# A change to a kernel

A Trainium2 kernel in Tile. Each change is traced through the code before it is run; then its result is given, and at the end why.

## The inputs

From the reference program:

~~~python
D_MODEL = 2048
BATCH = 1
SEQ = 512
DEPTH = 1
MEM_LEN = 256
NORM_EPS = 1e-6
DA_HEADS = 8
DA_QK_DIM = 64
DA_V_DIM = 2 * DA_QK_DIM
DA_WIDTH = DA_HEADS * DA_V_DIM
Q_BLOCK = 128
HG_HEADS = 8
HG_DK = 128
HG_DV = 128
HG_WIDTH = HG_HEADS * HG_DV
HG_CHUNK = 64
MIX_WIDTH = DA_WIDTH + HG_WIDTH
DA_Q_COLS = DA_HEADS * 2 * DA_QK_DIM
DA_K_COLS = DA_HEADS * 2 * DA_QK_DIM
DA_V_COLS = DA_WIDTH
HG_KEY_COLS = HG_HEADS * HG_DK
HG_VAL_COLS = HG_HEADS * HG_DV
IN_SIZES = (DA_Q_COLS, DA_K_COLS, DA_V_COLS, HG_KEY_COLS, HG_KEY_COLS, HG_VAL_COLS, HG_VAL_COLS)
IN_COLS = sum(IN_SIZES)
IN_SPLITS = tuple(int(v) for v in np.cumsum(IN_SIZES)[:-1])
REL_BUCKETS = 32
REL_MAX_DIST = 128
CX_HEADS = 4
CX_HEAD_DIM = 128
CX_WIDTH = CX_HEADS * CX_HEAD_DIM
FFN_HIDDEN = ((8 * D_MODEL // 3 + 255) // 256) * 256
kernel_name = "hymba_style_diffattn_hgrn2_hybrid"
_drawn_inputs = setup_inputs
def setup_inputs(seed: int = 0) -> dict:
    key = jax.random.key(seed)
    ks = jax.random.split(key, 24)
    def w(k, shape, fan_in):
        return jax.random.normal(k, shape, jnp.float32) * fan_in ** -0.5
    def gain(k, shape):
        return 1.0 + 0.02 * jax.random.normal(k, shape, jnp.float32)
    return {
        "x": jax.random.normal(ks[0], (BATCH, SEQ, D_MODEL), jnp.float32),
        "mem": jax.random.normal(ks[1], (BATCH, MEM_LEN, D_MODEL), jnp.float32),
        "w_in": w(ks[2], (DEPTH, D_MODEL, IN_COLS), D_MODEL),
        "w_out": w(ks[3], (DEPTH, MIX_WIDTH, D_MODEL), MIX_WIDTH),
        "w_cq": w(ks[4], (DEPTH, D_MODEL, CX_WIDTH), D_MODEL),
        "w_ckv": w(ks[5], (DEPTH, D_MODEL, 2 * CX_WIDTH), D_MODEL),
        "w_co": w(ks[6], (DEPTH, CX_WIDTH, D_MODEL), CX_WIDTH),
        "w_ffn_in": w(ks[7], (DEPTH, D_MODEL, 2 * FFN_HIDDEN), D_MODEL),
        "w_ffn_out": w(ks[8], (DEPTH, FFN_HIDDEN, D_MODEL), FFN_HIDDEN),
        "mix_pre_g": gain(ks[9], (DEPTH, D_MODEL)),
        "mix_post_g": gain(ks[10], (DEPTH, D_MODEL)),
        "cross_pre_g": gain(ks[11], (DEPTH, D_MODEL)),
        "cross_post_g": gain(ks[12], (DEPTH, D_MODEL)),
        "mem_norm_g": gain(ks[13], (DEPTH, D_MODEL)),
        "ffn_pre_g": gain(ks[14], (DEPTH, D_MODEL)),
        "ffn_post_g": gain(ks[15], (DEPTH, D_MODEL)),
        "da_subln_g": gain(ks[16], (DEPTH, DA_V_DIM)),
        "hg_onorm_g": gain(ks[17], (DEPTH, HG_DV)),
        "lambda_q1": 0.1 * jax.random.normal(ks[18], (DEPTH, DA_QK_DIM), jnp.float32),
        "lambda_k1": 0.1 * jax.random.normal(ks[19], (DEPTH, DA_QK_DIM), jnp.float32),
        "lambda_q2": 0.1 * jax.random.normal(ks[20], (DEPTH, DA_QK_DIM), jnp.float32),
        "lambda_k2": 0.1 * jax.random.normal(ks[21], (DEPTH, DA_QK_DIM), jnp.float32),
        "hg_lb_logits": 0.5 * jax.random.normal(ks[22], (DEPTH, HG_KEY_COLS), jnp.float32),
        "rel_bias": 0.1 * jax.random.normal(ks[23], (REL_BUCKETS, DA_HEADS), jnp.float32),
    }
def setup_inputs(seed=0):
    import zlib
    import numpy as np
    out = dict(_drawn_inputs(seed))
    spreads = {}
    factors = {'mix_post_g': 3.597,
     'cross_pre_g': 4.543,
     'cross_post_g': 13.967,
     'mem_norm_g': 2.948,
     'ffn_pre_g': 10.896,
     'ffn_post_g': 22.075,
     'da_subln_g': 4.352,
     'hg_onorm_g': 6.153}
    for name, (base, spread) in spreads.items():
        noise = np.random.default_rng([zlib.crc32(name.encode()), seed]).standard_normal(out[name].shape)
        drawn = base * np.exp(spread * noise) if base else spread * noise
        out[name] = __import__('jax').numpy.asarray(drawn.astype(out[name].dtype))
    for name, factor in factors.items():
        out[name] = (out[name] * factor).astype(out[name].dtype)
    return out
~~~

## The kernel

This version passes the check below. Parts that the changes do not touch are left out, as marked.

~~~python
import itertools
import math
from contextlib import ExitStack
import numpy as np
import concourse.bass as bass
import concourse.tile as tile
from concourse import mybir
from concourse.masks import make_identity
F32 = mybir.dt.float32
F32R = mybir.dt.float32r
U8 = mybir.dt.uint8
I8 = mybir.dt.int8
U32 = mybir.dt.uint32
AF = mybir.ActivationFunctionType
ALU = mybir.AluOpType
AX = mybir.AxisListType
PSUM = bass.MemoryType.PSUM
DRAM = bass.MemoryType.DRAM
P = 128
S = 512
D = 2048
NT = S // P
NK = D // P
NH = 8
MEM = 256
CXH = 4
FH = 5632
NHID = FH // P
EPS = 1e-6
LAM_INIT = 0.8 - 0.6 * math.exp(-0.0)
DA_SCALE = 64 ** -0.5
CX_SCALE = 128 ** -0.5
NEG = -1e30
FLOOR = 2.0 ** -60
LN_FLOOR = 60.0 * math.log(2.0)
LEVELS = (64, 32, 16, 8, 4, 2)
HS = LEVELS + (1,)
R_QDA, R_KDA, R_VDA, R_F, R_QHG, R_I, R_G = (1024 * i for i in range(7))
C_HGON, C_DASUB, C_LB, C_LAM = 0, 1, 2, 10
NCOL = 10
G_MIXPRE, G_CXPRE, G_MEM, G_FFNPRE = range(4)
G_MIXPOST, G_CXPOST, G_FFNPOST = range(3)
CHUNK = [tuple(512 * c + P * j for j in range(4)) for c in range(4)]
NCH = FH // 512
OUT_GROUPS = (range(0, 3), range(3, 7), range(7, 11))
def unit_plan():
    plan = []
    def a_form(w, col):
        plan.extend(("A", w, (col,), u) for u in range(2))
    def b_form(w, cols, kts):
        kts = tuple(kts)
        plan.extend(("B", w, tuple(cols), kts[i:i + 2]) for i in range(0, len(kts), 2))
# ... lines 53 to 90 left out
def pack_quads(w):
    out = np.zeros((NCH, 4, 4, P, 2, 512), np.float32)
    for c in range(NCH):
        for b in range(4):
            col = (b % 2) * FH + 512 * c
            blk = w[1024 * (b // 2):1024 * (b // 2 + 1), col:col + 512]
            out[c, b] = blk.reshape(4, 2, P, 512).transpose(0, 2, 1, 3)
    return out.reshape(NCH, 4, 4, P, 1024)
def pack_out(w):
    v = w.reshape(NCH, 2, 2, P, 2, 2, 512)
    return np.ascontiguousarray(v.transpose(0, 4, 1, 5, 3, 2, 6)).reshape(NCH, 2, 4, P, 1024)
# ... lines 102 to 116 left out
def level_masks():
    p = np.arange(P)[:, None]
    out = []
    for H in HS:
        n = np.repeat(np.arange(P // (2 * H)), H)
        m = [(p // (2 * H) == n) & ((p // H) % 2 == d) for d in range(2)]
        out.extend(m)
    return np.concatenate(out, axis=1).astype(np.float32)
class Build:
    LA = 2
    def __init__(self, tc, io, plan):
        self.tc, self.nc, self.io, self.plan = tc, tc.nc, io, plan
        self.pos = 0
        self.loaded = 0
        self.ready = {}
        self.hid = {}
        self.sums = {}
        self.dest = {}
        self.ahead = 60
        self.raw = {}
    def _load(self, i):
        if i < len(self.plan) and i not in self.raw:
            t = self.wraw.tile([P, 1024], F32, tag="raw", name=f"raw{i}")
            for sl in self.parts(i):
                self.nc.sync.dma_start(t[:, sl], self.io["w"][i][:, sl])
            self.raw[i] = t
    @staticmethod
    def parts(i):
        return (slice(0, 512), slice(512, 1024)) if i == 0 else (slice(0, 1024),)
    def _split(self, i):
        if i < len(self.plan) and i not in self.ready:
# ... lines 148 to 153 left out
            else:
                hi = self.wsp.tile([P, 1024], F32R, tag="hi", name=f"hi{i}")
                lo = self.wsp.tile([P, 1024], F32R, tag="lo", name=f"lo{i}")
# ... lines 157 to 165 left out
    def unit(self, want):
        i = self.pos
        assert self.plan[i] == want, (i, self.plan[i], want)
        self.pos += 1
        for j in range(i, i + self.LA + 1):
            self._split(j)
        for j in range(i + self.LA + 1, i + self.LA + 3):
            self._load(j)
        return self.ready.pop(i)
    def mm3(self, out, ah, al, bh, bl, start, stop, on=False):
        mm = self.nc.tensor.matmul
        mm(out, ah, bh, start=start, stop=False, skip_group_check=on)
        mm(out, ah, bl, start=False, stop=False, skip_group_check=on)
        mm(out, al, bh, start=False, stop=stop, skip_group_check=on)
    def a_form(self, w, col, hTh, hTl, n=S, t0=0, tick=None):
        ps = self.psA.tile([P, 512], F32, tag="a", name="psa")
# ... lines 182 to 193 left out
    def b_form(self, w, cols, kts, xT, ntok=NT, tok0=0, tick=None, us=None):
        ps = [self.psA.tile([P, 512], F32, tag="a", name="psb4") for _ in range(ntok)]
# ... lines 196 to 213 left out
    def psb(self, name="psb"):
        return self.psB.tile([P, 512], F32, tag="b", name=name)
    def rsqrt_mean(self, ss, n, cols=1, out=None):
        v = self.small.tile([P, 4], F32, tag="rs", name="rs")
        self.nc.vector.tensor_scalar(v[:, :cols], ss, 1.0 / n, EPS, op0=ALU.mult, op1=ALU.add)
        r = self.small.tile([P, 4], F32, tag="rr", name="rr") if out is None else out
        self.nc.gpsimd.tensor_tensor(r[:, :cols], v[:, :cols], self.mhalf[:, :cols], op=ALU.pow)
        return r
    def to_hT(self, t, rows, gain, hTh, hTl, js, pool):
        nc = self.nc
        for j in js:
            ps = self.psb("pst")
            for k in range(4):
                nc.tensor.transpose(ps[:, k * P:(k + 1) * P], rows[j][:, k * P:(k + 1) * P], self.ident)
            for k in range(4):
                self.gain_split(ps[:, k * P:(k + 1) * P], gain, 4 * j + k, hTh[j][:, k, t * P:(t + 1) * P],
                                hTl[j][:, k, t * P:(t + 1) * P])
    def ht_tiles(self, n=S):
        h = [self.ht.tile([P, 4, 512], F32R, tag=f"h{j}", name=f"hTh{j}") for j in range(4)]
        l = [self.ht.tile([P, 4, 512], F32R, tag=f"l{j}", name=f"hTl{j}") for j in range(4)]
        return h, l
    def gain(self, pool, row):
        g = pool.tile([P, D], F32, tag="g", name=f"gain{row}")
        self.nc.sync.dma_start(g, self.io["gains"][row:row + 1, :].broadcast_to([P, D]))
        return g
    def load_rows(self, pool, src, t, tag="x"):
        out = []
        for c in range(4):
            x = pool.tile([P, 512], F32, tag=tag, name="xr")
            self.nc.sync.dma_start(x, src[t * P:(t + 1) * P, 512 * c:512 * c + 512])
            out.append(x)
        return out
    def long_row(self, pool, src, t):
        x = pool.tile([P, 1, D], F32, tag="long", name="long", bufs=4)
        self.nc.sync.dma_start(x[:, 0, :], src[t * P:(t + 1) * P, :])
        return [x[:, 0, :]]
    def square(self, x, ss, c, pool):
        junk = pool.tile(list(x.shape), F32, tag="junk", name="junk", bufs=1)
        self.nc.scalar.activation(junk, x, AF.Square, accum_out=ss[:, c:c + 1])
    def row_rstd(self, rows, pool, out=None, ss=None):
        nc = self.nc
        if ss is None:
            ss = self.small.tile([P, 4], F32, tag="ss", name="ss")
            for c, row in enumerate(rows):
                self.square(row, ss, c, pool)
            ss = ss[:, :len(rows)]
        st = self.small.tile([P, 1], F32, tag="st", name="st")
        nc.vector.reduce_sum(st, ss, axis=AX.X)
        return self.rsqrt_mean(st, D, out=out)[:, 0:1]
    def gain_split(self, x, gain, kt, dh, dl):
        g = self.gcols[:, gain * NK + kt:gain * NK + kt + 1]
        self.nc.scalar.mul(dh, x, g)
        self.nc.vector.scalar_tensor_tensor(dl, x, g, dh.bitcast(F32), op0=ALU.mult, op1=ALU.subtract)
    def owed(self, t, rows, rn, pool):
        nc = self.nc
        r = self.row_rstd(rows, pool, rn[0][:, t:t + 1])
        yield
        dg = self.diagp.tile([P, P], F32, tag="diag", name="diag")
        nc.vector.tensor_scalar(dg, self.ident, r, None, op0=ALU.mult)
        ps = self.psb("psn")
        nc.tensor.matmul(ps[:, :P], self.ones, dg, start=True, stop=True)
        nc.scalar.copy(rn[1][:, t * P:(t + 1) * P], ps[:, :P])
        yield
    def pre_norm(self, t, rows, gain, hT, rn, pool):
        self.to_hT(t, rows, gain, *hT, range(2), pool)
        yield
        self.to_hT(t, rows, gain, *hT, range(2, 4), pool)
        yield
        yield from self.owed(t, rows, rn, pool)
    def gained(self, t, c, row, g, pool):
        if t not in self.sums:
            self.sums[t] = self.small.tile([P, 4], F32, tag="sums", name="sums")
        self.square(row, self.sums[t], c, pool)
        self.nc.vector.tensor_mul(row, row, g[:, 512 * c:512 * c + 512])
    def gained_from(self, t, c, row, ps, g, pool):
        if t not in self.sums:
            self.sums[t] = self.small.tile([P, 4], F32, tag="sums", name="sums")
        with self.tc.high_priority(self.ahead):
            self.square(ps, self.sums[t], c, pool)
            self.nc.vector.tensor_mul(row, ps, g[:, 512 * c:512 * c + 512])
    def post_norm(self, t, rows, res, pool, dst):
        nc = self.nc
        xr = self.load_rows(pool, res, t) if pool is not None else res
        r = self.row_rstd(None, None, ss=self.sums.pop(t))
        yield
        for c in range(4):
            nc.vector.scalar_tensor_tensor(rows[c], rows[c], r, xr[c], op0=ALU.mult, op1=ALU.add)
            nc.sync.dma_start(dst[t * P:(t + 1) * P, 512 * c:512 * c + 512], rows[c])
    def chains(self, ts, rows, gpre, res, dst, hT, pool):
        def one(t):
            yield from self.post_norm(t, rows[t], res, pool, dst)
            yield
            yield from self.pre_norm(t, rows[t], gpre, hT, self.rn, pool)
        return self.in_turn(*(one(t) for t in ts))
    @staticmethod
    def ticker(gen, n=1, every=1):
        calls = itertools.count()
        def tick():
            if next(calls) % every == 0:
                for _ in range(n):
                    next(gen, None)
        return tick
    def constants(self, const, c1, scr):
        nc, io = self.nc, self.io
        cols = const.tile([P, NCOL], F32, name="cols")
        nc.sync.dma_start(cols, io["cols"])
        self.g_on = cols[:, C_HGON:C_HGON + 1]
        self.g_da = const.tile([P, 1], F32, name="g_da")
        nc.vector.tensor_scalar(self.g_da, cols[:, C_DASUB:C_DASUB + 1], 1.0 - LAM_INIT, None, op0=ALU.mult)
        lg = cols[:, C_LB:C_LB + NH]
        mx = scr.tile([P, NH], F32, name="lbmx")
        nc.vector.tensor_copy(mx, lg)
        ex = scr.tile([P, NH], F32, name="lbex")
        nc.vector.tensor_sub(ex, lg, mx)
        nc.scalar.activation(ex, ex, AF.Exp)
        rc = scr.tile([P, NH], F32, name="lbrc")
        nc.vector.reciprocal(rc, ex)
        p0 = scr.tile([P, NH], F32, name="lbp")
        nc.vector.tensor_mul(p0, ex, rc)
        self.lb = const.tile([P, NH], F32, name="lb")
        nc.vector.tensor_sub(self.lb, p0, p0)
        self.lb1 = const.tile([P, NH], F32, name="lb1")
        nc.vector.tensor_scalar(self.lb1, self.lb, -1.0, 1.0, op0=ALU.mult, op1=ALU.add)
        lam = scr.tile([P, 4, 64], F32, name="lamv")
        nc.sync.dma_start(lam, io["lams"].unsqueeze(0).broadcast_to([P, 4, 64]))
        lp = scr.tile([P, 2, 64], F32, name="lamp")
        nc.vector.tensor_mul(lp, lam[:, 0:4:2, :], lam[:, 1:4:2, :])
        ls = scr.tile([P, 2], F32, name="lams")
        nc.vector.reduce_sum(ls, lp, axis=AX.X)
        nc.scalar.activation(ls, ls, AF.Exp)
        self.nlam = const.tile([P, 1], F32, name="nlam")
        nc.vector.tensor_sub(self.nlam, ls[:, 1:2], ls[:, 0:1])
        nc.vector.tensor_scalar(self.nlam, self.nlam, 1.0, -LAM_INIT, op0=ALU.mult, op1=ALU.add)
        masks = c1.tile([P, P * len(HS)], U8, name="masks")
        for i in range(2):
            n = min(512, masks.shape[-1] - 512 * i)
            mf = self.acc.tile([P, 512], F32, tag="acc", name="mf")
# ... lines 351 to 353 left out
    def bias_rows(self, scr, dram):
        nc, io = self.nc, self.io
        rb = scr.tile([33, NH], F32, name="rb")
        nc.vector.memset(rb[32:33, :], 1.0)
        nc.sync.dma_start(rb[0:32, :], io["rel_bias"])
        oh = self.acc.tile([P, 512], F32, tag="acc", name="oh")[:33, :384]
# ... lines 360 to 362 left out
        rt = self.acc.tile([P, 512], F32, tag="acc", name="rt")[:NH, :384]
        nc.vector.tensor_copy(rt, ps[:NH, :384])
        self.rdram = dram.tile([NH, P, 384], F32, name="rdram")
        one = dram.tile([NH, 384], F32, name="rone")
        nc.scalar.dma_start(one, rt)
        nc.scalar.dma_start(self.rdram.rearrange("h p u -> p h u"), one.unsqueeze(0).broadcast_to([P, NH, 384]))
    def start(self, const, c1, scr, xs, dram):
        nc, io = self.nc, self.io
        self.gcols = const.tile([P, 4 * NK], F32, name="gcols")
        nc.sync.dma_start(self.gcols, io["gcols"])
        nc.scalar.preload_act_table_set("natural_log_exp_and_others")
        self.ident = const.tile([P, P], F32, name="ident")
        make_identity(nc, self.ident)
        self.mhalf = const.tile([P, 4], F32, name="mhalf")
        nc.gpsimd.memset(self.mhalf, -0.5)
        self.ones = const.tile([P, P], F32, name="ones")
        nc.gpsimd.memset(self.ones, 1.0)
        self.rn = const.tile([P, NT], F32, name="rcol"), const.tile([P, S], F32, name="rrow")
        self.nr = const.tile([P, NT], F32, name="nrcol")
        hTh, hTl = self.hT = self.ht_tiles()
        xT = []
        def load(u, part=slice(0, 2)):
            if u < NK // 2:
                if u == len(xT):
                    xT.append(xs.tile([P, 2, S], F32, tag="xT", name="xT", bufs=4))
                nc.sync.dma_start(xT[u][:, part, :], io["xT"][u][:, part, :])
# ... lines 389 to 394 left out
        ps = [self.psA.tile([P, 512], F32, tag="a", name="psv") for _ in range(NT)]
# ... lines 396 to 414 left out
        for t in range(NT):
            for _ in norms[t]:
                pass
            v = self.vip.tile([P, 512], F32, tag="vi", name="vi")
# ... lines 419 to 421 left out
    def projections(self, h, hTh, hTl, tick):
        nc, at, R = self.nc, self.at, self.rn[1]
        if h % 2 == 0 and h:
# ... lines 425 to 429 left out
            for t in range(NT):
                v = self.vip.tile([P, 512], F32, tag="vi", name="vi")
# ... lines 432 to 435 left out
        z = at.tile([P, 2, S], F32, tag="z", name="z")
# ... lines 437 to 441 left out
        HALF = (slice(0, 64), slice(64, 128))
        qs = at.tile([P, 2, S], F32R, tag="qda", name="qda")
        ps = self.a_form("w_in", R_QDA + h * P, hTh, hTl, tick=tick)
        y = self.acc.tile([P, S], F32, tag="acc", name="qy")
# ... lines 446 to 449 left out
        ks = at.tile([P, 2, S], F32R, tag="kda", name="kda")
        kl = at.tile([P, 2, S], F32R, tag="kdl", name="kdl")
        ps = self.a_form("w_in", R_KDA + h * P, hTh, hTl, tick=tick)
        y = self.acc.tile([P, S], F32, tag="acc", name="ky")
# ... lines 454 to 460 left out
        qh = at.tile([P, S], F32, tag="qhg", name="qhg", bufs=2)
# ... lines 462 to 465 left out
    def store_cat(self, h, which, make):
        nc = self.nc
        if h < NH - 1:
            c = self.acc.tile([P, 512], F32, tag="acc", name=f"cat{h}{which}")
            make(c)
            self.cat[(h, which)] = c
        else:
            c = self.at.tile([P, 512], F32, tag="M", name=f"cat{h}{which}")
            make(c)
            dh, dl = self.cat_dst(h, which)
            nc.scalar.copy(dh, c)
            nc.vector.tensor_sub(dl, c, dh.bitcast(F32))
    @staticmethod
    def in_turn(*gens):
        gens = list(gens)
        while gens:
            for g in list(gens):
                if next(g, "end") == "end":
                    gens.remove(g)
            yield
    def diff_attention(self, h, r):
        nc, at, small, vv = self.nc, self.at, self.small, r["v"]
        T = at.tile([P, 256], F32, tag="T", name="T")
# ... lines 489 to 492 left out
        oda = at.tile([P, NT, P], F32, tag="o", name="oda")
        sm = small.tile([P, 2, NT], F32, tag="sm", name="sm")
        ssd = small.tile([P, NT], F32, tag="ssd", name="ssd")
        for qt in range(NT):
# ... lines 497 to 499 left out
            for m in range(2):
# ... lines 501 to 504 left out
                nm = small.tile([P, 1], F32, tag="nm", name="nm")
                nc.vector.reduce_max(nm, ps[:, :w], axis=AX.X, negate=True)
                p = at.tile([P, 512], F32, tag="p", name="p", bufs=3)
# ... lines 508 to 513 left out
            cf = small.tile([P, 1], F32, tag="cf", name="cf")
# ... lines 515 to 521 left out
            aT = at.tile([P, 512], F32, tag="aT", name="aT")
# ... lines 523 to 530 left out
        r0 = small.tile([P, NT], F32, tag="r0", name="r0")
# ... lines 532 to 546 left out
    def recurrence(self, h, r):
        nc, at, small = self.nc, self.at, self.small
        z, qh, ii = r["z"], r["qh"], r["i"]
        A = at.tile([P, 2, S], F32, tag="A", name="A")
# ... lines 551 to 559 left out
        kk = at.tile([P, S], F32, tag="kk", name="kk")
        nc.vector.tensor_scalar(kk, f, -1.0, 1.0, op0=ALU.mult, op1=ALU.add)
        yield
        b = at.tile([P, S], F32, tag="b", name="b")
        lf = at.tile([P, S], F32, tag="M", name="lf")
        nc.vector.tensor_scalar(lf, f, FLOOR, None, op0=ALU.max)
        nc.scalar.activation(lf, lf, AF.Ln)
        zm = at.tile([P, S], F32, tag="M", name="zm")
# ... lines 568 to 573 left out
        AT = at.tile([P, NT, P], F32, tag="AT", name="AT")
        nc.gpsimd.memset(AT, 0.0)
        qk = at.tile([P, S], F32, tag="M", name="qk")
        nc.gpsimd.tensor_mul(qk, qh, kk)
        def tl(x, H):
            return x.rearrange("p (n two h) -> p n two h", two=2, h=H)
        def view(x, o, *dims):
            return bass.AP(x.tensor, x.offset + o, [list(x.ap[0])] + [list(d) for d in dims])
        def halves(M, H, first):
            return view(M, P if first else H, (2 * H, S // (2 * H)), (1, H))
        def add_level(H, M):
            ps = self.psb("psl")
            for t in range(0, NT, 2):
                nc.tensor.matmul(ps[:, 64 * t:64 * t + P], M[:, (t + 1) * P:(t + 2) * P],
                                 view(M, t * P + H, (2 * P - H, 2), (2 * H, 64 // H), (1, H)), start=True, stop=True)
            for t in range(0, NT, 2):
                shape = lambda x: x.rearrange("p (d n h) -> p d n h", d=2, h=H)
                nc.vector.copy_predicated(view(AT, t * P + H, (P - H, 2), (2 * H, 64 // H), (1, H)),
                                          shape(self.masks[H]), shape(ps[:, 64 * t:64 * t + P]))
        yield
        for H in LEVELS:
            M = at.tile([P, S + P], F32, tag="M", name="M")
# ... lines 596 to 605 left out
            if H == LEVELS[0]:
                M1 = at.tile([P, S + P], F32, tag="M", name="M1")
# ... lines 608 to 613 left out
                dg = small.tile([P, NT], F32, tag="dg", name="dg")
# ... lines 615 to 617 left out
        kd = at.tile([P, S], F32, tag="M", name="kd")
# ... lines 619 to 625 left out
        kdT = at.tile([P, S], F32, tag="M", name="kdT")
        nc.scalar.copy(kdT[:, :3 * P], pst[:, :3 * P])
        eb = at.tile([P, S], F32, tag="qe", name="eb")
# ... lines 629 to 634 left out
        St = at.tile([P, 3, P], F32, tag="S", name="St")
# ... lines 636 to 648 left out
        og = at.tile([P, NT, P], F32, tag="og", name="og")
        ssg = small.tile([P, NT], F32, tag="ssd", name="ssg")
# ... lines 651 to 669 left out
    def run(self):
        with ExitStack() as st:
            tc = self.tc
            pool = lambda name, bufs=1, **k: st.enter_context(tc.tile_pool(name=name, bufs=bufs, **k))
# ... lines 674 to 680 left out
            self.acc = self.right.enter_context(tc.tile_pool(name="acc", bufs=16, side="right"))
            self.wraw = self.right.enter_context(tc.tile_pool(name="wraw", bufs=3, side="right"))
# ... lines 683 to 685 left out
            self.x1d = dram.tile([S, D], F32, name="x1d")
            self.x2d = dram.tile([S, D], F32, name="x2d")
            self.od = dram.tile([8, 2, NCH, P, 512], F32, name="od")
            with tc.tile_pool(name="c1", bufs=1) as c1, tc.tile_pool(name="vi", bufs=8) as self.vip:
                with tc.tile_pool(name="scr", bufs=1) as scr, tc.tile_pool(name="xs", bufs=2) as xs:
                    self.start(const, c1, scr, xs, dram)
                with tc.tile_pool(name="at", bufs=1) as at:
# ... lines 693 to 711 left out
        def ct(i, t):
            while todo and 2 * todo[0][0] + todo[0][1] < i + 5:
                h, w = todo.pop(0)
                dh, dl = self.cat_dst(h, w)
                c = self.cat.pop((h, w))
                with self.tc.high_priority(self.ahead):
                    nc.scalar.copy(dh, c)
                    nc.vector.tensor_sub(dl, c, dh.bitcast(F32))
            return cth[i // 4][:, i % 4, t * P:(t + 1) * P], ctl[i // 4][:, i % 4, t * P:(t + 1) * P]
# ... lines 721 to 724 left out
        for _ in bg:
            pass
    def out_pass(self, chunks, n, tick, g=None, pool=None):
        nc = self.nc
        for c in chunks:
            ps = self.b_form("w_out", CHUNK[c], self.pairs[:n], self.ct, tick=tick)
            for t in range(NT):
                a = self.acc.tile([P, 512], F32, tag="acc", name="mixed")
                if g is None:
                    nc.scalar.copy(a, ps[t])
                else:
                    self.gained_from(t, c, a, ps[t], g, pool)
                self.rows[t][c] = a
    def mem_norm(self, hT, rn, pool):
        for k in range(0, NK, 2):
            x = pool.tile([P, 2, MEM], F32, tag="x", name="memT")
            self.nc.sync.dma_start(x, self.io["memT"][k // 2])
            for a in range(2):
                h, l = (v[(k + a) // 4][:, (k + a) % 4, :] for v in hT)
                self.gain_split(x[:, a, :], G_MEM, k + a, h, l)
            yield
        for t in range(MEM // P):
            yield from self.owed(t, self.load_rows(pool, self.io["mem"], t), rn, pool)
    def cross(self):
        nc, tc, io = self.nc, self.tc, self.io
        with ExitStack() as st, self.right as rt:
            pool = lambda name, bufs=1: st.enter_context(tc.tile_pool(name=name, bufs=bufs))
            side = lambda name, bufs: rt.enter_context(tc.tile_pool(name=name, bufs=bufs, side="right"))
            af1 = pool("af1")
            cst = st.enter_context(ExitStack())
            cx = cst.enter_context(tc.tile_pool(name="cx", bufs=1))
            kT = [cx.tile([P, MEM], F32, name=f"ckT{h}") for h in range(CXH)]
            vm = [cx.tile([P, 512], F32, name=f"cv{m}") for m in range(2)]
            rm = cx.tile([P, 2], F32, name="rmcol"), cx.tile([P, MEM], F32, name="rmrow")
            gp = side("gp", 1)
            xp = side("xp", 5)
            with tc.tile_pool(name="mp", bufs=1) as mp:
                mh = [mp.tile([P, 4, MEM], F32R, name=f"mh{j}") for j in range(4)]
                ml = [mp.tile([P, 4, MEM], F32R, name=f"ml{j}") for j in range(4)]
# ... lines 764 to 773 left out
                for half in range(2):
                    for c in range(2):
# ... lines 776 to 779 left out
                        for i in range(2):
                            r = self.rows[2 * half + i][c]
                            with tc.high_priority(300):
                                nc.vector.tensor_add(r, r, ps[i])
                            self.gained(2 * half + i, c, r, gpost, xp)
# ... lines 785 to 797 left out
            ca = cst.enter_context(tc.tile_pool(name="ca", bufs=1))
            oTh = [ca.tile([P, S], F32R, name=f"coh{h}") for h in range(CXH)]
            oTl = [ca.tile([P, S], F32R, name=f"col{h}") for h in range(CXH)]
            def attend(h, qx):
                pT = ca.tile([P, 2, S], F32, tag="pT", name="pT")
                pp = []
                for u in range(2):
# ... lines 805 to 808 left out
                    nm = self.small.tile([P, 2], F32, tag="cnm", name="nm")
                    nc.vector.reduce_max(nm, ps, axis=AX.X, negate=True)
                    p = ca.tile([P, 2, MEM], F32, tag="cp", name="cp", bufs=2)
                    sm = self.small.tile([P, 2], F32, tag="csm", name="csm")
# ... lines 813 to 815 left out
                    rc = self.small.tile([P, 2], F32, tag="crc", name="crc")
                    nc.vector.reciprocal(rc, sm)
                    for i in range(2):
                        nc.vector.tensor_scalar(p[:, i, :], p[:, i, :], rc[:, i:i + 1], None, op0=ALU.mult)
                    pp.append(p)
                yield
# ... lines 822 to 836 left out
            for h in range(CXH):
# ... lines 838 to 840 left out
                qx = ca.tile([P, S], F32, tag="qx", name="qx", bufs=2)
                nc.vector.scalar_tensor_tensor(qx, ps, CX_SCALE, self.rn[1], op0=ALU.mult, op1=ALU.mult)
                bg = attend(h, qx)
            gpost = self.gain(gp, G_CXPOST)
            ox = lambda i, t: (oTh[i][:, t * P:(t + 1) * P], oTl[i][:, t * P:(t + 1) * P])
            rows = [[self.acc.tile([P, 512], F32, tag="acc", name="co") for _ in range(4)] for _ in range(NT)]
            keep = [self.ht.tile([P, 2, 1024], F32R, tag=tag, name="wco") for tag in ("h2", "l2", "h3", "l3")]
# ... lines 848 to 851 left out
            ps = [[self.psA.tile([P, 512], F32, tag="a", name="pswo") for _ in range(2)] for _ in range(2)]
            def co(c, kt, hi, lo):
                for t in range(2):
                    self.mm3(ps[c][t], *ox(kt, t), hi, lo, kt == 0, kt == CXH - 1)
                    tick()
# ... lines 857 to 877 left out
            a11, a12 = (af1.tile([P, 8, 256], F32, name=n) for n in ("a11", "a12"))
            def first_half():
                yield from self.in_turn(*(self.operand_rows(t, rows[t], (a11, a12), xp) for t in range(2)))
                yield from self.operand(1, a11, self.ht, ("h0", "l0"))
                yield from self.operand(2, a12, self.ht, ("h1", "l1"))
            bg = first_half()
            for c in (2, 3, 0, 1):
# ... lines 885 to 891 left out
            af2 = st.enter_context(tc.tile_pool(name="af2", bufs=1, reuse_waits="tile"))
            a21, a22, x1 = (af2.tile([P, 8, 256], F32, name=n) for n in ("a21", "a22", "x1"))
            flat = lambda x: x.rearrange("p k t -> p (k t)")
            def second_half():
                yield from self.in_turn(*(self.operand_rows(t, rows[t], (a21, a22), xp) for t in (2, 3)))
                nc.vector.tensor_sub(flat(x1), flat(a22), flat(a21))
                yield from self.operand(5, x1, self.ht, ("h2", "l2"))
                nc.vector.scalar_tensor_tensor(flat(x1), flat(a11), -1.0, flat(x1), op0=ALU.mult, op1=ALU.subtract)
                yield from self.operand(6, x1, self.ht, ("h3", "l3"))
            bg = second_half()
            tick = self.ticker(bg)
            self.bank = {}
            self.early = []
            for c in range(2):
                cols = tuple(range(512 * c, 512 * c + 512, P))
                for p, k0 in ((1, 0), (2, NK // 2)):
                    self.banks(p)
                    for g in range(4):
                        hi, lo = self.unit(("B", "w_ffn_in", cols, (k0 + 2 * g, k0 + 2 * g + 1)))
                        self.product(p, g, hi, lo, tick)
                self.early.append(dict(self.bank))
            for _ in bg:
                pass
            rt.close()
            self.aside = ExitStack()
            self.a2 = self.aside.enter_context(tc.tile_pool(name="a2", bufs=1, side="right", reuse_waits="tile"))
            nc.vector.scalar_tensor_tensor(flat(a12), flat(x1), -1.0, flat(a12), op0=ALU.mult, op1=ALU.subtract)
            nc.vector.tensor_sub(flat(a21), flat(a11), flat(a21))
            for p, x in ((3, a12), (7, a21), (4, a22)):
                for _ in self.operand(p, x, self.a2, (f"h{p}", f"l{p}")):
                    pass
    def operand_rows(self, t, rows, halves, pool):
# ... lines 924 to 927 left out
        for j in range(4):
# ... lines 929 to 931 left out
            for k in range(4):
# ... lines 933 to 935 left out
                if k % 2:
                    nc.vector.tensor_scalar(dst, ps[:, k * P:(k + 1) * P], g, None, op0=ALU.mult)
                else:
                    nc.scalar.mul(dst, ps[:, k * P:(k + 1) * P], g)
            yield
        r = self.row_rstd(rows, pool, self.rn[0][:, t:t + 1])
        nc.vector.tensor_scalar(self.nr[:, t:t + 1], r, -1.0, None, op0=ALU.mult)
        yield
    def operand(self, p, x, pool, tags):
        hi, lo = (pool.tile([P, 8, 256], F32R, tag=tag, name=f"a{p}{tag[0]}") for tag in tags)
        self.A[p] = hi, lo
        for sl in (slice(0, 4), slice(4, 8)):
            self.nc.scalar.copy(hi[:, sl, :], x[:, sl, :])
            self.nc.vector.tensor_sub(lo[:, sl, :], x[:, sl, :], hi[:, sl, :].bitcast(F32))
            yield
    CHAIN = {1: "y", 6: "y", 7: "y", 4: "y", 5: "z", 3: "z", 2: "w"}
    def banks(self, p, last=False):
        which = self.CHAIN[p]
        if last and p == 4:
            self.bank["v"] = [self.psb("psv") for _ in range(2)]
        elif p in (1, 5, 2):
            if which == "y":
                self.bank[which] = [self.psA.tile([P, 512], F32, tag="a", name="psy") for _ in range(2)]
            else:
                self.bank[which] = [self.psb(f"ps{which}") for _ in range(2)]
        return self.bank[which]
    def product(self, p, g, hi, lo, tick=None, n=4, tiles=(0, 1), alone=False):
        bank = self.bank["v" if alone else self.CHAIN[p]]
        ah, al = self.A[p]
        order = [(a, i) for a in range(2) for i in tiles]
        if g == n - 1:
            order = [(a, i) for i in tiles for a in range(2)]
        for a, i in order:
            j = 2 * g + a
            sl = slice(512 * a, 512 * a + 512)
            self.mm3(bank[i], ah[:, j, i * P:(i + 1) * P], al[:, j, i * P:(i + 1) * P], hi[:, sl], lo[:, sl],
                     j == 0 and (alone or p in (1, 5, 2)), j == 2 * n - 1, not alone and p in (6, 7, 4, 3))
            if tick:
                tick()
    SLOT = {1: "0", 2: "1", 5: "2", 6: "3"}
    @staticmethod
    def sequence(n, early, last):
        run = lambda p: [(p, g) for g in range(n)]
        both = [(6, 0)]
        for g in range(1, n):
            both += [(6, g), (3, g - 1)]
        both.append((3, n - 1))
        if early:
            return run(5) + both + run(7) + run(4)
        return run(1) + (run(2) + run(5) + both + run(7) if last else run(5) + both + run(7) + run(2)) + run(4)
    def ffn(self):
        nc, tc, io = self.nc, self.tc, self.io
        NEED = {1: 0, 5: 1, 6: 3, 2: 2}
        rounds = [("in", c, 0, 4) for c in range(NCH)]
        rounds += [("out", gr, cp, len(OUT_GROUPS[gr])) for gr in range(len(OUT_GROUPS)) for cp in range(2)]
        with ExitStack() as st:
            pool = lambda name, bufs=1: st.enter_context(tc.tile_pool(name=name, bufs=bufs, reuse_waits="tile"))
            stage = pool("stage", 16)
            rawp = pool("rawq", 12)
            steps, loads = [], []
            for r, (kind, c, cp, n) in enumerate(rounds):
                for p, g in self.sequence(n, r < 2, r == len(rounds) - 1):
                    need = [NEED[p]] if p in NEED else []
                    if r < 2:
                        need = {5: [0, 1], 4: [2]}.get(p, need)
                    elif r == len(rounds) - 1 and p == 4:
                        need = [2]
                    for b in need:
                        loads.append(io["wq"][c, b, g] if kind == "in" else io["wo"][OUT_GROUPS[c][g], cp, b])
                    steps.append((r, p, g, len(loads)))
            tiles, kept, got, done = [], {}, [0], [0]
            ready, later = [], []
            end = len(rounds) - 1
            def buf():
                return stage.tile([P, 512], F32, tag="st", name="st")
            def load_to(n):
                while len(tiles) < min(n, len(loads)):
                    x = rawp.tile([P, 1024], F32, tag="r", name="q")
                    nc.sync.dma_start(x, loads[len(tiles)])
                    tiles.append(x)
            def take():
                load_to(got[0] + 1)
                x, tiles[got[0]] = tiles[got[0]], None
                got[0] += 1
                return x
            def split(x):
                hi = self.wsp.tile([P, 1024], F32R, tag="hi", name="qh")
                lo = self.wsp.tile([P, 1024], F32R, tag="lo", name="ql")
                nc.scalar.copy(hi, x)
                nc.vector.tensor_sub(lo, x, hi.bitcast(F32))
                ready.append((hi, lo))
            def prep(n):
# ... lines 1028 to 1032 left out
                with tc.high_priority(self.ahead):
                    if p == 1 or (p == 5 and r < 2):
                        kept[0, g] = take()
                    if p == 1:
# ... lines 1037 to 1051 left out
                    elif p == 2:
                        y = take()
                        split(y)
                        if r < end:
                            add(kept[0, g], y)
                    else:
                        x = kept.pop((0, g))
                        if r < 2 or r == end:
                            add(x, take())
                        split(x)
            def step(n):
# ... lines 1063 to 1069 left out
                if r == end and p == 4:
                    last.append(ready.pop(0))
                    if g == units - 1:
                        for i in range(2):
                            for k, w in enumerate(last):
                                self.product(p, k, *w, n=units, tiles=(i,), alone=True)
                else:
                    self.product(p, g, *ready.pop(0), n=units)
            tmp, last = {}, []
            def keep(name, which):
                tmp[name] = [buf() for _ in range(2)]
                for i in range(2):
                    nc.scalar.copy(tmp[name][i], self.bank[which][i])
            def begin(c):
                self.bank = self.early[c]
                with tc.high_priority(self.ahead):
                    keep(f"s1{c}", "y")
                    add_to(f"s1{c}", "w")
            def add_to(name, which):
                for i in range(2):
                    nc.vector.tensor_add(tmp[name][i], tmp[name][i], self.bank[which][i])
            def finish(half, gate, up):
                pst = [self.psb("psh") for _ in range(2)]
                for i in range(2):
                    t = 2 * half + i
                    s = buf() if half else gate[i]
                    nc.scalar.activation(s, gate[i], AF.Silu, scale=self.rn[0][:, t:t + 1])
                    nc.vector.scalar_tensor_tensor(up[i], up[i], self.nr[:, t:t + 1], s, op0=ALU.mult, op1=ALU.mult)
                    for q in range(4):
                        nc.tensor.transpose(pst[q // 2][:, 256 * (q % 2) + P * i:256 * (q % 2) + P * (i + 1)],
# ... lines 1100 to 1106 left out
            def put(p, c, x):
                hi = stage.tile([P, 512], F32R, tag="st", name="oh")
                lo = stage.tile([P, 512], F32R, tag="st", name="ol")
                nc.scalar.copy(hi, x)
                nc.vector.tensor_sub(lo, x, hi.bitcast(F32))
                nc.scalar.dma_start(self.od[p, 0, c], hi.bitcast(F32))
                nc.scalar.dma_start(self.od[p, 1, c], lo.bitcast(F32))
            def operands(c, half):
                if half == 0:
# ... lines 1116 to 1118 left out
                    return
                (a11, a12), (a21, a22) = tmp["a1"], tmp["a2"]
                x = buf()
                nc.vector.tensor_sub(x, a22, a21)
                put(5, c, x)
                yield
                put(4, c, a22)
                yield
                nc.vector.scalar_tensor_tensor(x, a11, -1.0, x, op0=ALU.mult, op1=ALU.subtract)
                put(6, c, x)
                yield
                nc.vector.scalar_tensor_tensor(a12, x, -1.0, a12, op0=ALU.mult, op1=ALU.subtract)
                put(3, c, a12)
                yield
                nc.vector.tensor_sub(a21, a11, a21)
                put(7, c, a21)
            def after_in(r, c, p):
                if p == 1:
# ... lines 1137 to 1151 left out
                elif p == 7:
                    add_to("p5", "y")
                else:
                    tmp["a2"] = finish(1, self.bank["y"], tmp["p5"])
                    later.append(operands(c, 1))
            acc = [[None] * 4 for _ in range(NT)]
            WHERE = {1: (0, 0, "y"), 5: (1, 1, "z"), 6: (0, 1, "y"), 3: (0, 1, "z"), 7: (1, 1, "y"), 2: (0, 0, "w"),
                     4: (1, 0, "y")}
            def after_out(cp, p, last=False):
                if last and p == 7:
                    for i in range(2):
                        with tc.high_priority(self.ahead):
                            nc.vector.tensor_add(acc[2 + i][2], acc[2 + i][2], self.bank["y"][i])
                half, n, which = WHERE[p]
                if last and p == 4:
                    which = "v"
                for i in range(2):
                    t, col = 2 * half + i, 2 * cp + n
                    if acc[t][col] is None:
                        acc[t][col] = buf()
                        nc.scalar.copy(acc[t][col], self.bank[which][i])
                    else:
                        with tc.high_priority(self.ahead):
                            nc.vector.tensor_add(acc[t][col], acc[t][col], self.bank[which][i])
            def fetch(gr, p):
                tags = [k + self.SLOT[p] for k in "hl"] if p in self.SLOT else [f"{k}{p}" for k in "hl"]
                where = self.ht if p in self.SLOT else self.a2
                ch = OUT_GROUPS[gr]
                self.A[p] = tuple(where.tile([P, 8, 256], F32R, tag=tag, name=f"o{p}{tag[0]}") for tag in tags)
                for k in range(2):
                    for u in range(0, len(ch), 2):
                        n = min(2, len(ch) - u)
                        x = rawp.tile([P, 1024], F32, tag="r", name="or")
# ... lines 1185 to 1188 left out
            SIGN = (1, -1, 1, -1)
            def totals():
                for t in range(NT):
                    for col in range(2):
                        total(t, col)
                        yield
            def total(t, col):
                if t not in self.sums:
                    self.sums[t] = self.small.tile([P, 4], F32, tag="sums", name="sums")
                nc.scalar.activation(tmp["junk"][:, :512], acc[t][col], AF.Square,
                                     accum_out=self.sums[t][:, col:col + 1])
                nc.vector.tensor_mul(acc[t][col], acc[t][col], tmp["gain"][:, 512 * col:512 * col + 512])
            def close(t):
                rr = self.row_rstd(None, None, ss=self.sums.pop(t))
                neg = self.small.tile([P, 1], F32, tag="neg", name="neg")
                nc.vector.tensor_scalar(neg, rr, -1.0, None, op0=ALU.mult)
                for col in range(4):
                    x = acc[t][col]
                    nc.vector.scalar_tensor_tensor(x, x, rr if SIGN[col] > 0 else neg[:, 0:1],
                                                   tmp["x2", t][:, 512 * col:512 * col + 512],
                                                   op0=ALU.mult, op1=ALU.add)
                    nc.sync.dma_start(io["out"][t * P:(t + 1) * P, 512 * col:512 * col + 512], x)
            def residual(t, tag):
                tmp["x2", t] = self.ht.tile([P, D], F32, tag=tag, name="x2r")
                nc.sync.dma_start(tmp["x2", t], self.x2d[t * P:(t + 1) * P, :])
            def after_last(p):
                if p == 1:
                    tmp["gain"] = self.ht.tile([P, D], F32, tag="h0", name="gainf")
                    nc.sync.dma_start(tmp["gain"], io["gains"][G_FFNPOST:G_FFNPOST + 1, :].broadcast_to([P, D]))
                    tmp["junk"] = self.ht.tile([P, D], F32, tag="l0", name="junkf")
# ... lines 1219 to 1239 left out
            begin(1)
            begin(0)
            for n, (r, p, g, _) in enumerate(steps):
                if n and r == 1 and steps[n - 1][0] == 0:
                    self.bank = self.early[1]
                step(n)
                kind, c, cp, units = rounds[r]
# ... lines 1247 to 1249 left out
                if g == units - 1:
                    if kind == "in":
                        after_in(r, c, p)
                        if c == NCH - 1:
                            fetch(0, p)
                    else:
                        after_out(cp, p, r == end)
                        if r == end:
# ... lines 1258 to 1262 left out
    def b_form_in(self, psp, w, cols, kts, xT):
        keep, self.psA = self.psA, _Retag(psp, "b")
        try:
            return self.b_form(w, cols, kts, xT)
        finally:
            self.psA = keep
class _Retag:
    def __init__(self, pool, tag):
        self.pool, self.tag = pool, tag
    def tile(self, shape, dt, tag=None, name=None):
        return self.pool.tile(shape, dt, tag=self.tag, name=name)
class tc_at:
    BUFS = {"M": 3}
    def __init__(self, pool):
        self.pool = pool
    def tile(self, shape, dt, tag, name, bufs=None):
        return self.pool.tile(shape, dt, tag=tag, name=name, bufs=bufs or self.BUFS.get(tag, 1))
_W = ("w_in", "w_out", "w_cq", "w_ckv", "w_co", "w_ffn_in")
_GPRE = ("mix_pre_g", "cross_pre_g", "mem_norm_g", "ffn_pre_g")
_GPOST = ("mix_post_g", "cross_post_g", "ffn_post_g")
_L = ("lambda_q1", "lambda_k1", "lambda_q2", "lambda_k2")
def kernel(**inputs):
# ... lines 1285 to 1306 left out
    io = {k: nc.dram_tensor(f"in_{k}", v.shape, mybir.dt.from_np(v.dtype), kind="ExternalInput").ap()
          for k, v in arrays.items()}
    io["out"] = nc.dram_tensor("out_0", (S, D), F32, kind="ExternalOutput").ap()
    with tile.TileContext(nc) as tc:
        Build(tc, io, plan).run()
    r = run_bass_kernel_spmd(nc, [{f"in_{k}": v for k, v in arrays.items()}], core_ids=[0])
    return r.results[0]["out_0"].reshape(1, S, D)
~~~

## The check

Each version is built for the chip and then run in the instruction-level simulator with its race detector on. The run must end, and the outputs must be finite and agree with the reference within bounds. A version can fail by a data race, a semaphore race, a deadlock, NaN or inf, wrong values, a read of memory that it has not written, or a refusal by the build. The simulator fills memory that was never written with NaN and refuses most reads of bytes that still belong to an earlier tile. Tile gives a tile its slot at its first write; tiles of one tag take their slots in the order in which the code first writes them, while other ready work may be reordered; a deadlock over slots is found when the kernel is built. The race detector takes semaphore waits and drains, with what follows from them, as order. Queue order serves between TensorE's matmuls and transposes, except in the row-tile case below; on another engine it does not order a compute instruction's write after an earlier compute instruction's read, whatever the distance. It also counts as data races, when nothing orders them, two engines on one PSUM bank and 32-partition quadrant, reads included; two matmuls from different row tiles of one tiling mode into one bank and quadrant; and two Pool instructions in which different Q7 cores both read or both write the same 16 partitions, the cores being counted from each operand's start partition. A wait on an engine's compute instruction covers its earlier compute instructions. Most reads of SBUF or PSUM bytes last written under another tensor's name are refused, padding included.

## Change 1, to the kernel above

~~~diff
--- before.py
+++ after.py
@@ -898,6 +898,10 @@
                 yield from self.operand(5, x1, self.ht, ("h2", "l2"))
                 nc.vector.scalar_tensor_tensor(flat(x1), flat(a11), -1.0, flat(x1), op0=ALU.mult, op1=ALU.subtract)
                 yield from self.operand(6, x1, self.ht, ("h3", "l3"))
+                nc.vector.scalar_tensor_tensor(flat(a12), flat(x1), -1.0, flat(a12), op0=ALU.mult, op1=ALU.subtract)
+                yield
+                nc.vector.tensor_sub(flat(a21), flat(a11), flat(a21))
+                yield
             bg = second_half()
             tick = self.ticker(bg)
             self.bank = {}
@@ -915,8 +919,6 @@
             rt.close()
             self.aside = ExitStack()
             self.a2 = self.aside.enter_context(tc.tile_pool(name="a2", bufs=1, side="right", reuse_waits="tile"))
-            nc.vector.scalar_tensor_tensor(flat(a12), flat(x1), -1.0, flat(a12), op0=ALU.mult, op1=ALU.subtract)
-            nc.vector.tensor_sub(flat(a21), flat(a11), flat(a21))
             for p, x in ((3, a12), (7, a21), (4, a22)):
                 for _ in self.operand(p, x, self.a2, (f"h{p}", f"l{p}")):
                     pass
@@ -992,6 +994,8 @@
             pool = lambda name, bufs=1: st.enter_context(tc.tile_pool(name=name, bufs=bufs, reuse_waits="tile"))
             stage = pool("stage", 16)
             rawp = pool("rawq", 12)
+            for _ in range(2):
+                rawp.tile([P, 1024], F32, tag="r", name="skip")
             steps, loads = [], []
             for r, (kind, c, cp, n) in enumerate(rounds):
                 for p, g in self.sequence(n, r < 2, r == len(rounds) - 1):
@@ -1030,7 +1034,7 @@
                 r, p, g, upto = steps[n]
                 load_to(upto + 4)
                 add = lambda x, y: nc.vector.tensor_add(x, x, y)
-                with tc.high_priority(self.ahead):
+                with tc.high_priority(250 if n < 4 else self.ahead):
                     if p == 1 or (p == 5 and r < 2):
                         kept[0, g] = take()
                     if p == 1:
@@ -1082,7 +1086,7 @@
                     nc.scalar.copy(tmp[name][i], self.bank[which][i])
             def begin(c):
                 self.bank = self.early[c]
-                with tc.high_priority(self.ahead):
+                with tc.high_priority(250 if c == 0 else 0):
                     keep(f"s1{c}", "y")
                     add_to(f"s1{c}", "w")
             def add_to(name, which):
@@ -1237,8 +1241,9 @@
                     for t in range(2, 4):
                         total(t, 2)
                         close(t)
+            begin(0)
             begin(1)
-            begin(0)
+            self.bank = self.early[0]
             for n, (r, p, g, _) in enumerate(steps):
                 if n and r == 1 and steps[n - 1][0] == 0:
                     self.bank = self.early[1]
~~~

### Trace

1. The diff, hunk by hunk.
 - `second_half` gains two Vector operations at its end, on `a12` and `a21` in place, with a `yield` after each.
 - The same two operations leave the place after `self.a2` is opened.
 - `ffn` calls `rawp.tile(...)` twice, tag `r`, name `skip`, and drops both results.
 - `prep` uses priority 250 for n < 4, else 60.
 - `begin` uses priority 250 for c == 0, else 0.
 - The calls become `begin(0)`, `begin(1)`, followed by `self.bank = self.early[0]`. PSUM tags `a` and `b`, stage tag `st` and the names `s10`, `s11` are involved.

2. Values of the moved operations. `x1` is first a22 - a21. The next line makes it -a11 - x1, that is -a11 - a22 + a21. `operand(6, x1, ...)` only reads it. The moved line gives a12 = -x1 - a12, and the last gives a21 = a11 - a21. In the old place `x1`, `a11`, `a12` and `a21` held the same contents, since the printed code between reads only `self.A` pairs and weights. The results are unchanged.

3. Could an earlier reader of `a12` or `a21` now see the new value? `a21` is read by `tensor_sub(flat(x1), flat(a22), flat(a21))`, earlier in the same generator. `a12` is read by `operand(2, a12, ...)` in `first_half`. That generator must have ended before `bg = second_half()` rebinds it, or `self.A[2]` could never be complete for `product(2, ...)`. The draining line itself is among those left out, but the tick count of that loop is unaffected by the diff. Tile tracks the write after the read across ScalarE and VectorE, so a wait is put there. This closes on tracked dependencies.

4. Are the new steps traced before `a12` and `a21` are consumed? Each `operand_rows` yields 3 + 4 + 1 times; `in_turn` yields eight rounds and once more when both end, making 9. Operand 5 adds 2 (11), operand 6 adds 2 (13), the new lines add 2 (15). One product has 2 x 2 = 4 ticks, so p = 1 of c = 0 has 4 x 4 = 16. All fifteen fit before p = 2 starts. `for _ in bg: pass` would drain any rest, and stands before the consumers `(3, a12), (7, a21), (4, a22)`.

5. Does the longer generator hold PSUM? The transposes in `operand_rows` are the steps that use PSUM there; they end by about tick 6, as before. The two new steps touch SBUF only. The early pass leaves two `y` pairs in tag `a` and two `w` pairs in tag `b`, and nothing in the added steps asks for a further bank.

6. Neighbours on VectorE. The second new operation does not read the first's result: it reads `a11`, `a21`. The first reads `x1`, written by an earlier VectorE instruction. The Trainium skill's VectorE page says that program order does not make a same-engine read after write safe; Tile supplies the semaphore. All operands are full 128-partition SBUF tiles from partition 0 in F32, so start quadrants agree and the operation is legal.

7. Pool lifetimes. `a12` is in `af1` and `a21` in `af2`, both closed with `st` at the end of `cross`. The moved operations now come before `rt.close()`, which closes right-side pools holding none of their operands. No access lies outside a pool's life.

8. The `skip` tiles. Do they take two of 12 `rawq` slots for good? A tile gets its slot at its first write, and neither is written or read. They therefore occupy no slot and shift no rotation; the 12 slots stay for `load_to`. They have the tag's shape [P, 1024] F32, so slot size stays 4096 bytes. No byte of them is read, so no unwritten read exists. If they did count, ten slots would remain; that is a question of builder behaviour that the stated rule answers in favour of no effect.

9. `begin` order. In trip one `self.bank` is `early[0]`; `keep("s10", "y")` fills two stage tiles from the first y pair, and `add_to("s10", "w")` adds the first w pair. Trip two does the same for `s11`. Names differ, so nothing is overwritten. Four of 16 stage slots are used, as before. The added line restores `self.bank = self.early[0]`, the same dict object that the old second call left. Without it round 0 would use the wrong y pair; with it p = 6 accumulates on the right one.

10. Could p = 6 reach the y banks before `keep` has copied them? `product(6, ...)` writes `bank["y"]` with start False, after `begin` in the code. The write after read is tracked whatever priority is given. For c = 1 the copy has priority 0, so it may be issued later, yet the same dependency holds the round 1 product back. Between the copy on ScalarE and a matmul in the same bank, Tile's same-bank serialisation applies too.

11. PSUM slots and deadlock. Round 0 begins with p = 5, whose `banks(5)` takes two `b` tiles. They wait for a w pair to be released, which `add_to("s10", "w")` does. That instruction needs only finished early products and stage slots. `begin(1)` likewise depends on no later step. When `finish` wants two more `b` banks, the second w pair's release stands earlier in the code and is ready, so low priority delays it without making a cycle.

12. Hoisting by 250. `begin(0)` may be considered before the `a2` operand splits. Its stage bytes can lie on old `af1` or `af2` bytes; a stage tile must wait for those tiles' last reads, and those readers do not wait on stage. The splits write `a2` on the other side. No circle appears.

13. `prep` for n = 0 to 3 belongs to p = 5 of round 0. It takes raw tiles loaded by `load_to`, and splits them into `hi` and `lo` of `wsp`. Tiles of one tag keep their code order of first write, so a boosted prep cannot take a slot ahead of an earlier weight unit; it waits for matmuls that depend on none of it. Part of `prep` and of `step` is left out, but only the priority changes there. The file already uses 300 in `cross`.

14. Weighing. No certain fault was found. The riskiest new access is the early in-place write of `a12` and `a21`, closed by the drained `first_half` and by `for _ in bg: pass`. Next is the changed bank state, closed by `self.bank = self.early[0]`. Residual doubt lies in how the builder treats never-written tiles and the new scheduling order. The forecast is that the version passes.

Verdict before the run: it passes the check (chance of passing: 87 in 100).

### Result

The version passed the check. It also gave the right result on a Trainium2 chip.

## Why change 1 passed

A near version deadlocked:

~~~text
DeadlockException: Deadlock detected!
Tile q_11065 (needed by I-11066, InstDMACopy from kernel.py::1020) is waiting for a slot of tag 'r' of pool 'rawl' (bufs=2); all of that tag's slots are held by q_10757, q_10776.
Tile q_11508 (needed by I-11509, InstDMACopy from kernel.py::1020) is waiting for a slot of tag 'r' of pool 'rawq' (bufs=10); all of that tag's slots are held by q_10717, q_10736, q_11224, q_11243, q_11264, q_11285, q_11400, q_11418, q_11456, q_11484.
If the tiles on a line above must be live at the same time, raise bufs= for their tag or give some of them another tag.
  line 1317, in kernel: with tile.TileContext(nc) as tc:
~~~

From that version to this one:

~~~diff
--- before.py
+++ after.py
@@ -994,9 +994,7 @@
             pool = lambda name, bufs=1: st.enter_context(tc.tile_pool(name=name, bufs=bufs, reuse_waits="tile"))
             stage = pool("stage", 16)
-            few, many = pool("rawl", 2), pool("rawq", 10)
-            slots = [0]
-            def raw(name):
-                slots[0] += 1
-                return (many if (slots[0] - 1) % 12 < 10 else few).tile([P, 1024], F32, tag="r", name=name)
+            rawp = pool("rawq", 12)
+            for _ in range(2):
+                rawp.tile([P, 1024], F32, tag="r", name="skip")
             steps, loads = [], []
             for r, (kind, c, cp, n) in enumerate(rounds):
@@ -1017,5 +1015,5 @@
             def load_to(n):
                 while len(tiles) < min(n, len(loads)):
-                    x = raw("q")
+                    x = rawp.tile([P, 1024], F32, tag="r", name="q")
                     nc.sync.dma_start(x, loads[len(tiles)])
                     tiles.append(x)
@@ -1188,5 +1186,5 @@
                     for u in range(0, len(ch), 2):
                         n = min(2, len(ch) - u)
-                        x = raw("or")
+                        x = rawp.tile([P, 1024], F32, tag="r", name="or")
                         nc.sync.dma_start(x[:, :512 * n].rearrange("p (c n) -> p c n", n=512),
                                           self.od[p, k, ch[u]:ch[u] + n].rearrange("c p n -> p c n"))
~~~

The easiest place to break is the supply of raw weight tiles. `load_to` runs ahead of use, while `kept[0, g] = take()` holds some tiles until `x = kept.pop((0, g))`. What keeps it right is `rawp = pool("rawq", 12)` with the single tag `r`: tiles of one tag are first written in code order (the stated Tile rule), so a later load cannot pass an earlier one, and any freed slot of the twelve serves the next load.

The near version chose by count, `(slots[0] - 1) % 12 < 10`, between ten slots and two. Its message has q_11065 waiting on `rawl`, held by q_10757 and q_10776. `rawq` is held by two older tiles and eight numbered after 11065. Judged by those numbers, four holders are older and eight overtook q_11065. In one tag of twelve, the four would leave eight slots and the eight could not go first. Likely the older ones are `kept` tiles and the eight cannot be consumed, since `take` goes in order; part of `prep` is left out, so the full circle is not shown.

The two `skip` tiles are never written and so take no slot. The build found the near deadlock, so no program of it reached a chip.

The trace in hindsight. Step 8 decided most: the `skip` tiles take no slot and twelve remain for `load_to`. It did not ask whether loads could overtake each other or what the `kept` tiles hold; step 13 states the one-tag order, but applies it only to `hi` and `lo` of `wsp`. The recounts hold: 15 yields against 16 ticks, and four of 16 stage slots. Step 3 rested on a left-out draining line, step 11 on an unprinted PSUM slot count, and step 12 on a guess about placement. The result settles the doubt over never-written tiles and the new priorities for this build, and the chip run gave the right result.

To carry over. When a rotating buffer is split into two pools or given placeholder tiles, check which tiles stay live while later loads run ahead: code order of first write holds within one tag, not across two, and a tile never written takes no slot.
